# A change to a kernel

A Trainium2 kernel in raw Bass. Each change is traced through the code before it is run; then its result is given, and at the end why.

## The inputs

From the reference program:

~~~python
D_MODEL = 1024
BATCH = 1
SEQ = 512
DEPTH = 1
GRID_W = 64
CTX_LEN = 256
SSD_HEADS = 8
SSD_HEAD_DIM = 64
SSD_INNER = SSD_HEADS * SSD_HEAD_DIM
SSD_STATE = 64
SSD_GROUPS = 2
SSD_CONV = 5
SSD_XBC = SSD_INNER + 2 * SSD_GROUPS * SSD_STATE
SSD_COLS = SSD_INNER + SSD_XBC + 2 * SSD_HEADS
HG_HEADS = 4
HG_DK = 128
HG_DV = 128
HG_INNER = HG_HEADS * HG_DV
HG_COLS = 5 * HG_INNER
D_MIX = SSD_INNER + HG_INNER
IN_COLS = SSD_COLS + HG_COLS
CHUNK = 64
N_EXPERTS = 32
TOP_K = 4
D_FF = D_MODEL
SWIGLU_ALPHA = 1.702
SWIGLU_LIMIT = 7.0
MOE_BLOCK = 128
EPS = 1e-6
kernel_name = 'hybrid_ssd_hgrn2_moe_diffusion_block'
_drawn_inputs = setup_inputs
def setup_inputs(seed: int = 0) -> dict:
    key = jax.random.key(seed)
    ks = jax.random.split(key, 26)
    f32 = jnp.float32
    nrm = lambda k, shape, s: jax.random.normal(k, shape, f32) * s
    dt0 = jnp.exp(jax.random.uniform(ks[10], (DEPTH, 2, SSD_HEADS), f32, math.log(1e-3), math.log(1e-1)))
    return {
        'x': nrm(ks[0], (BATCH, SEQ, D_MODEL), 1.0),
        'c': nrm(ks[1], (BATCH, D_MODEL), 1.0),
        'ctx': nrm(ks[2], (BATCH, CTX_LEN, D_MODEL), 1.0),
        'c_ctx': nrm(ks[3], (D_MODEL,), 1.0),
        'ada_w': nrm(ks[4], (DEPTH, D_MODEL, 6 * D_MODEL), 0.5 * D_MODEL ** -0.5),
        'ada_b': nrm(ks[5], (DEPTH, 6 * D_MODEL), 0.02),
        'mix_pre_norm': 1.0 + nrm(ks[6], (DEPTH, D_MODEL), 0.02),
        'mix_post_norm': 1.0 + nrm(ks[7], (DEPTH, D_MODEL), 0.02),
        'w_in': nrm(ks[8], (DEPTH, D_MODEL, IN_COLS), D_MODEL ** -0.5),
        'w_out': nrm(ks[9], (DEPTH, D_MIX, D_MODEL), D_MIX ** -0.5),
        'ssd_conv_w': nrm(ks[11], (DEPTH, SSD_CONV, SSD_XBC), SSD_CONV ** -0.5),
        'ssd_conv_b': nrm(ks[12], (DEPTH, SSD_XBC), 0.02),
        'ssd_dt_bias': dt0 + jnp.log(-jnp.expm1(-dt0)),
        'ssd_a_log': jnp.log(jax.random.uniform(ks[13], (DEPTH, 2, SSD_HEADS), f32, 1.0, 16.0)),
        'ssd_d': 1.0 + nrm(ks[14], (DEPTH, SSD_HEADS), 0.1),
        'ssd_norm': 1.0 + nrm(ks[15], (DEPTH, SSD_INNER), 0.02),
        'hg_lb': 1.0 + nrm(ks[16], (DEPTH + 1, 2, HG_INNER), 0.1),
        'hg_norm': 1.0 + nrm(ks[17], (DEPTH, HG_INNER), 0.02),
        'ffn_pre_norm': 1.0 + nrm(ks[18], (DEPTH, D_MODEL), 0.02),
        'ffn_post_norm': 1.0 + nrm(ks[19], (DEPTH, D_MODEL), 0.02),
        'router_w': nrm(ks[20], (DEPTH, D_MODEL, N_EXPERTS), D_MODEL ** -0.5),
        'router_b': nrm(ks[21], (DEPTH, N_EXPERTS), 0.01),
        'moe_w1': nrm(ks[22], (DEPTH, N_EXPERTS, D_MODEL, 2 * D_FF), D_MODEL ** -0.5),
        'moe_b1': nrm(ks[23], (DEPTH, N_EXPERTS, 2 * D_FF), 0.02),
        'moe_w2': nrm(ks[24], (DEPTH, N_EXPERTS, D_FF, D_MODEL), D_FF ** -0.5),
        'moe_b2': nrm(ks[25], (DEPTH, N_EXPERTS, D_MODEL), 0.02),
    }
def setup_inputs(seed=0):
    import zlib
    import numpy as np
    out = dict(_drawn_inputs(seed))
    spreads = {}
    factors = {'ctx': 5.511,
     'c_ctx': 6.275,
     'mix_pre_norm': 2.938,
     'mix_post_norm': 3.113,
     'ssd_conv_b': 3.393,
     'ssd_norm': 4.904,
     'hg_lb': 8.0,
     'hg_norm': 5.884,
     'ffn_post_norm': 25.707,
     'router_b': 4.283,
     'moe_b1': 8.0,
     'moe_b2': 8.0,
     'ssd_d': 2.751}
    for name, (base, spread) in spreads.items():
        noise = np.random.default_rng([zlib.crc32(name.encode()), seed]).standard_normal(out[name].shape)
        drawn = base * np.exp(spread * noise) if base else spread * noise
        out[name] = __import__('jax').numpy.asarray(drawn.astype(out[name].dtype))
    for name, factor in factors.items():
        out[name] = (out[name] * factor).astype(out[name].dtype)
    return out
~~~

## The kernel

This version passes the check below. Parts that the changes do not touch are left out, as marked.

~~~python
from contextlib import ExitStack
import numpy as np
import concourse.bass as bass
from concourse import mybir
F32 = mybir.dt.float32
BF16 = mybir.dt.bfloat16
F16 = mybir.dt.float16
U32 = mybir.dt.uint32
ALU = mybir.AluOpType
ACT = mybir.ActivationFunctionType
AX = mybir.AxisListType.X
P = 128
D = 1024
KD = D // P
# ... lines 15 to 17 left out
NL, NCX = SEQ // P, CTX // P
NT = NL + NCX
# ... lines 20 to 23 left out
HH, HD = 4, 128
HIN = HH * HD
NE, TOPK, DFF = 32, 4, 1024
# ... lines 27 to 38 left out
CW = CONV - 4
CX0 = SEQ + 4
# ... lines 41 to 61 stand in the diff
CONVS = [4, 5, 0, 1, 2, 3]
BACK_G = [("g", t) for t in range(NL)]
BACK_Z = [("z", t) for t in range(NL)]
TAIL = [("ada", j) for j in range(4, 12)]
HDIRS = [[0], [0, 1], [0, 1], [1]]
HSUM = [0, 1, 3, 5, 6]
OUTS = [(n, t) for t in range(NL) for n in ("out0", "out1")]
UNITS = FIRST + HEAD + list(FILL.values()) + BACK1 + BACK_G + BACK_Z + OUTS
NU = {u: i for i, u in enumerate(UNITS)}
# ... lines 71 to 78 stand in the diff
CC, _o = {}, 0
for _n, _w in (("c", 16), ("mpre", 8), ("fpre", 8), ("cw", 30), ("cb", 6), ("adb", 48)):
# ... lines 81 to 100 left out
    m.append(np.eye(P, dtype=bool))
# ... lines 102 to 134 left out
def program(nc, x, ctx_in, cols, rows, w_ada, w_in, w_out, w_rt, w1, w2, bb, cf_in, cu_in, rc_in, out):
    with ExitStack() as es:
        sems = {}
        def sem(n):
            if n not in sems:
                sems[n] = es.enter_context(nc.semaphore(n))
            return sems[n]
# ... lines 142 to 145 left out
        ident, le, ge, gt, lt, ones, iota = [cf[:, i * P:(i + 1) * P] for i in range(7)]
# ... lines 147 to 157 left out
        so = sb("so", [P, 3, NL * HH])
        dts = sb("dts", [P, 5, NT, 16])
        ea = sb("ea", [P, 2, NL, HH])
# ... lines 161 to 164 left out
        arena = sb("arena", [P, ARENA])
# ... lines 166 to 171 left out
        def at(o, n, pat=None, **kw):
            v = arena[:, o:o + n]
            return v.rearrange(pat, **kw) if pat else v
        HT, W0, LA0, K0, CXR0 = take(KD * 768), take(8192), take(4096), take(4096), take(6 * CW)
        QV0, S0, T0, LB0, HN0 = take(5120), take(4096), take(5632), take(2048), take(4096)
# ... lines 177 to 180 left out
        la = at(LA0, 4096, "p (d c n) -> p d c n", d=2, c=NL)
        kk = at(K0, 4096, "p (d c n) -> p d c n", d=2, c=NL)
        lac = at(CXR0, 2048, "p (d c n) -> p d c n", d=2, c=NCX)
        kc = at(CXR0 + 2048, 2048, "p (d c n) -> p d c n", d=2, c=NCX)
        cv = at(CXR0, 6 * CW, "p (m n) -> p m n", m=6)
        qT = at(QV0, 2048, "p (h t) -> p h t", h=HH)
        vv = at(QV0 + 2048, 3072, "p (c n) -> p c n", c=NT)
        Gs = at(T0, 1024, "p (d h t) -> p d h t", d=2, h=HH)
        eG = at(T0 + 1024, 1024, "p (d h t) -> p d h t", d=2, h=HH)
        kT = at(T0 + 2048, 1024, "p (d h t) -> p d h t", d=2, h=HH)
        EE = at(T0 + 3072, 2048, "p (b w h t) -> p b w h t", b=2, w=2, h=HH)
        scr = at(T0 + 5120, 512, "p (h t) -> p h t", h=HH)
# ... lines 193 to 196 left out
        junk = at(T0 + 4096, 1024)
        lbraw = at(T0 + 2048, 2048)
        adaw = at(LA0, 16384, "p (l k n) -> p l k n", l=4, k=2)
        Wk = {r: at(o, 4096, "p (k n) -> p k n", k=2) for r, o in (("A", W0), ("B", W0 + 4096))}
        tk = at(T0 + 1024, 1024, "p (b n) -> p b n", b=2)
        dtT = at(T0 + 3072, NT * P)
        osb = la[:, 0]
        zz = at(LA0 + 2048, 2048, "p (c n) -> p c n", c=NL)
        gg = at(K0, 2048, "p (c n) -> p c n", c=NL)
        SS = at(K0 + 2048, 2048, "p (d c n) -> p d c n", d=2, c=NL)
        xs = at(S0, 3072, "p (t n) -> p t n", t=NT)
        Bt = at(S0 + 3072, 768, "p (t n) -> p t n", t=NT)
        vw = at(T0 + 1024, 1024, "p (b n) -> p b n", b=2)
        ES = at(T0, 2048, "p (b d h t) -> p b d h t", b=2, d=2, h=HH)
        ys = at(T0 + 2048, 1024, "p (b n) -> p b n", b=2)
        yt = at(T0 + 3072, 512)
        nidb, gtb, ltb = [at(S0 + 3904 + 64 * j, 64).bitcast(BF16) for j in range(3)]
        junk2 = at(T0 + 4608, 1024)
        mixT = at(QV0, 4096, "p (k t) -> p k t", k=KD)
        x1 = [at(o + 1024 * j, 1024) for o in (LA0, K0) for j in range(2)]
        x1n = [at(o, 1024) for o in (CXR0, CXR0 + 1024, 32768, 33792)]
# ... lines 218 to 225 stand in the diff
        HALVES = (3, 9)
        M0 = 40960
# ... lines 228 to 245 left out
        dg = at(CXR0, 2048, "p (c k t) -> p c k t", c=NL, k=TOPK)
# ... lines 247 to 254 left out
        rcv = {n: rc[:, s] for n, s in RC.items()}
# ... lines 256 to 275 left out
        M3 = at(T0 + 3456, NL * NE, "p (c e) -> p c e", c=NL)
        OH = at(T0 + 4000, NL * TOPK * NE, "p (c k e) -> p c k e", c=NL, k=TOPK)
        lg = at(T0 + 3584, NL * NE, "p (c e) -> p c e", c=NL)
        rt = at(T0 + 3712, KD * NE, "p (k e) -> p k e", k=KD)
        top = sb("top", [P, NL, 8])
        topi = sb("topi", [P, NL, 8], U32)
        topf = at(T0 + 3968, NL * 8, "p (c k) -> p c k", c=NL)
# ... lines 283 to 292 left out
        ps = [pall[:, b, :] for b in range(8)]
        xn_d = nc.dram_tensor("xn_d", (SEQ, D), F32, kind="Internal").ap()
        x1_d = nc.dram_tensor("x1_d", (SEQ, D), F32, kind="Internal").ap()
        yp_d = nc.dram_tensor("yp_d", (SEQ * TOPK, D), F32, kind="Internal").ap()
        g_d = nc.dram_tensor("g_d", (1, D), F32, kind="Internal").ap()
        ada_d = nc.dram_tensor("ada_d", (8, 512), F32, kind="Internal").ap()
        bp_d = nc.dram_tensor("bp_d", (3, NE, 3 * D), BF16, kind="Internal").ap()
# ... lines 300 to 307 left out
            def done(ins, s):
                ins.then_inc(sem(s), 1)
                n[s] = n.get(s, 0) + 1
                eng.wait_ge(sem(s), n[s])
# ... lines 312 to 314 left out
        def state(d, c):
            if c == (0, NL - 1)[d]:
                return vv[:, NL + d]
# ... lines 318 to 323 stand in the diff
        def _(sp):
            nc.sync.dma_start(cf[:], cf_in).then_inc(sem("consts_in"), 16)
# ... lines 326 to 329 left out
            def load(i):
                name, j = LOADS[i]
                for p in BEFORE[name, j] if i >= 4 else ():
                    sp.wait_ge(sem("unit_done"), LAST[p] + 1)
                if name == "ada":
                    b, l = j // 4, j % 4
                    src = w_ada[256 * l:256 * l + 256, 2048 * b:2048 * b + 2048]
                    to = adaw[:, l] if b == 0 else Wk[ROOM[name, j]]
                elif name == "out":
                    src = w_out[j]
                    to = W[ROOM[name, j]]
                else:
                    o, n = COL[name]
                    src = w_in[:, KD * o:KD * (o + n)]
                    to = W[ROOM[name, j]][:, :, 0:n]
                src = src.rearrange("(k p) n -> p k n", p=P) if name == "ada" else src.rearrange("p (k n) -> p k n", k=KD)
                nc.sync.dma_start(to, src).then_inc(sem(f"ada_in{i}" if i < 4 else f"w_in{ROOM[name, j]}"), 16)
                if LOADS[i - 2] in (("ada", 7), ("ada", 11)):
                    b = LOADS[i - 2][1] // 4 - 1
                    sp.wait_ge(sem("unit_read"), NU[LOADS[i - 2]] + 1)
                    for g in range(4):
                        nc.sync.dma_start(ada_d[4 * b + g:4 * b + g + 1, :], arow[32 * g:32 * g + 1, :]).then_inc(sem("ada_out"), 16)
            for b in range(NT // 2):
                load_x(b)
# ... lines 354 to 372 stand in the diff
            sp.wait_ge(sem("ada_out"), 16 * len(TAIL))
            nc.sync.dma_start(mf[:], ada_d.rearrange("a b -> (a b)")[D:3 * D].rearrange("(m p) -> p m", p=P),
                              allow_slow_non_contiguous=True).then_inc(sem("post_in"), 16)
            for h in range(2):
                nc.sync.dma_start(gw[:, h, :], ada_d.rearrange("a (q b) -> q (a b)", q=1)[:, 3 * D * h:3 * D * h + D].to_broadcast([P, D]))\
# ... lines 378 to 380 left out
            nc.sync.dma_start(pst, rows[:, o:o + 4096].rearrange("a (b n) -> a b n", b=4).to_broadcast([P, 4, D]))\
              .then_inc(sem("post_in"), 16)
            load(AT["out", 0])
            sp.wait_ge(sem("mix_turned"), NL)
            for j, o in enumerate((LA0, K0)):
# ... lines 386 to 394 left out
            def load_bias_heavy(e):
                nc.sync.dma_start(bpt[BIASH, :], bp_d[:, e, :].rearrange("r a n -> r (a n)")).then_inc(sem("biasH_in"), 16)
            def load_bias_light(e):
                nc.sync.dma_start(bpt[BIASL, :], bp_d[:, e, :].rearrange("r a n -> r (a n)")).then_inc(sem("biasL_in"), 16)
# ... lines 399 to 402 left out
            load(AT["out", 1])
            nc.sync.dma_start(rc, rc_in).then_inc(sem("rc_in"), 16)
            sp.wait_ge(sem("bias_stored"), 48)
            load_bias_heavy(FIRST_E)
            for c in range(NL):
# ... lines 408 to 411 left out
                if c == 2:
                    sp.wait_ge(sem("unit_done"), len(UNITS))
# ... lines 414 to 455 left out
            nc.sync.dma_start(gw2, g_d.to_broadcast([P, D])).then_inc(sem("res_in"), 16)
# ... lines 457 to 467 left out
        def _(pe):
            mm = nc.tensor.matmul
            tp = nc.tensor.transpose
            def unit(u):
                name, j = u
                i = AT[group(u)]
                if i < 4:
                    pe.wait_ge(sem(f"ada_in{i}"), 16)
                else:
                    pe.wait_ge(sem(f"w_in{ROOM[group(u)]}"), 16 * ROUND[group(u)])
# ... lines 478 to 481 left out
                elif FREED[u] >= 0:
                    pe.wait_ge(sem("unit_read"), FREED[u] + 1)
                if name == "ada":
                    l = j % 4
                    b = ps[BANK[u]]
                    w = adaw[:, l] if j < 4 else Wk[ROOM[u]]
# ... lines 488 to 495 left out
                w, b = W[ROOM[group(u)]], ps[BANK[u]]
# ... lines 497 to 503 left out
                if name == "ds":
                    pe.wait_ge(sem("unit_read"), NU["dt", 0] + 1)
                    for t in range(NT):
                        last = mm(b[:, t * 16:(t + 1) * 16], dtT[:, t * P:(t + 1) * P], quad[:, 16:32], start=True, stop=True)
# ... lines 508 to 514 stand in the diff
                        lhs = hT[:, k, a:a + P]
                        o, rhs = b, w[:, k, :]
# ... lines 517 to 520 left out
                    elif name in ("xl", "bl", "cl"):
                        a = dict(x=j * P, b=0, c=P)[name[0]]
                        o, lhs, rhs = b, w[:, k, a:a + P], hN[:, k, :]
                    elif name in ("xc", "bc"):
                        a = dict(x=j * P, b=0)[name[0]]
# ... lines 526 to 530 left out
            def ada_turn():
                pe.wait_ge(sem("unit_read"), 4)
                for m in range(4):
                    last = tp(ps[3][:, m * P:(m + 1) * P], arow[:, m * P:(m + 1) * P], ident)
                last.then_inc(sem("arow_turned"), 1)
            pe.wait_ge(sem("consts_in"), 32)
            def turn_x(t):
                pe.wait_ge(sem("x_normed"), t + 1)
                for h in range(2):
# ... lines 540 to 544 left out
                    for m in range(4):
                        last = tp(ps[5 + n % 2][:, m * P:(m + 1) * P], xt[:, t, (4 * h + m) * P:(4 * h + m + 1) * P], ident)
                    last.then_inc(sem("x_turned"), 1)
            for t in range(NT):
                turn_x(t)
            pe.wait_ge(sem("sc_ready"), 1)
# ... lines 551 to 557 stand in the diff
                pe.wait_ge(sem("la_ready"), c + 1)
                if c:
                    pe.wait_ge(sem("hu_read"), HSUM[c])
                for d in range(2):
                    for h in range(HH):
# ... lines 563 to 577 stand in the diff
                        pe.wait_ge(sem("level_read"), lv - 1)
                    for h in range(HH):
                        rhs = EE[:, lv % 2, 0, h, :] if L < 7 else qT[:, h, c * P:(c + 1) * P]
# ... lines 581 to 583 left out
                    if L == 0:
                        pe.wait_ge(sem("g_copied"), 2 * (c + 1))
# ... lines 586 to 591 stand in the diff
                        pe.wait_ge(sem("unit_read"), NU["v", c] + 1)
                        pe.wait_ge(sem("hkw"), HSUM[c + 1])
                        for d in HDIRS[c]:
                            for h in range(HH):
                                sl = slice(h * HD, (h + 1) * HD)
                                last = mm(ps[3 + d][:, sl], tk[:, d, sl], vv[:, c, sl], start=True, stop=True)
                            last.then_inc(sem("hu_done"), 1)
# ... lines 599 to 613 stand in the diff
                    pe.wait_ge(sem("hd_exp"), n)
                    far = 1 - t if t == d else None
# ... lines 616 to 620 left out
                    unit(back.pop(0))
                pe.wait_ge(sem("hkw"), n)
                for h in range(HH):
                    sl = slice(h * HD, (h + 1) * HD)
# ... lines 625 to 630 stand in the diff
            pe.wait_ge(sem("unit_read"), NU["ds", 0] + 1)
            for c in range(NL):
                if c >= 2:
                    pe.wait_ge(sem("o_sum"), c)
                for h in range(HH):
                    sl = slice(h * HD, (h + 1) * HD)
# ... lines 637 to 639 left out
            for u in back:
                unit(u)
# ... lines 642 to 653 left out
            for t in range(NT):
# ... lines 655 to 657 left out
                for m in range(5):
                    b = ps[3 + 2 * (t % 2)][:, m * P:(m + 1) * P] if m < 4 else ps[4 + 2 * (t % 2)][:, 0:P]
                    last = tp(b, cv[:, m, o:o + P], ident)
                last.then_inc(sem("xs_turned"), 1)
            def turn_out(n):
# ... lines 663 to 671 left out
                for m in range(4):
                    last = tp(ps[3][:, m * P:(m + 1) * P], src[:, m * P:(m + 1) * P], ident)
                last.then_inc(sem("mix_turned"), 1)
            back = BACK_G + BACK_Z[:2]
            pe.wait_ge(sem("xs_read"), NT)
            done = 0
            for n, (d, t) in enumerate(STEPS):
# ... lines 679 to 693 left out
                if t > 1 and back:
                    unit(back.pop(0))
# ... lines 696 to 1110 left out
        def _(act):
# ... lines 1112 to 1116 left out
            def read(u):
                name, j = u
                act.wait_ge(sem("unit_done"), NU[u] + 1)
                b = ps[BANK[u]]
                if name == "ada":
                    if j % 4 != 3:
                        if NU[u]:
                            act.wait_ge(sem("unit_read"), NU[u])
                        act.sem_inc(sem("unit_read"), 1)
                        return
                    if j > 3:
                        act.wait_ge(sem("arow_turned"), 1)
                    if j > 7:
                        act.wait_ge(sem("ada_out"), 16 * 4)
                    i = A(arow[:], b, ACT.Copy)
                elif name in ("ff", "fb"):
                    d = int(name == "fb")
                    i = A(kk[:, d, j, :] if j < NL else kc[:, d, j - NL, :], b, ACT.Sigmoid)
                elif name == "q":
                    i = A(qT[:, j, :], b, ACT.Silu)
                elif name == "v":
                    i = A(vv[:, j, :], b, ACT.Copy)
                elif name in ("xl", "bl", "cl", "xc", "bc"):
                    m = dict(x=j, b=4, c=5)[name[0]]
                    if CONVS.index(m) >= 2:
                        act.wait_ge(sem("conv_done"), CONVS.index(m) - 1)
                    else:
                        act.wait_ge(sem("raw_zeroed"), 1)
                    i = A(raw[:, m % 2, 2:2 + SEQ], b, ACT.Copy) if name[1] == "l" else \
                        A(raw[:, m % 2, 6 + SEQ:6 + SEQ + CTX], b[:, 0:CTX], ACT.Copy)
                elif name == "dt":
                    A(dtT[:, CTX:NT * P], b, ACT.Copy)
                    i = A(dtT[:, 0:CTX], ps[6][:, 0:CTX], ACT.Copy)
                elif name == "ds":
                    i = A(dts[:, 0].rearrange("p t n -> p (t n)"), b[:, 0:NT * 16], ACT.Copy)
                elif name == "g":
                    i = A(gg[:, j, :], b, ACT.Silu)
                else:
                    i = A(zz[:, j, :], b, ACT.Silu)
                i.then_inc(sem("unit_read"), 1)
# ... lines 1157 to 1177 left out
            for l in range(4):
                read(("ada", l))
            act.wait_ge(sem("mod_ready"), 2)
            act.wait_ge(sem("h_read"), 2 * NT)
            for k in range(KD):
                last = A(hN[:, k, :], hN[:, k, :], ACT.Identity, bias=mcol[:, k, 0:1], scale=Am[:, k, 0:1])
# ... lines 1184 to 1190 stand in the diff
                A(la[:, :, c, :], la[:, :, c, :], ACT.Ln).then_inc(sem("la_ready"), 1)
            def sums(c):
                if c:
                    act.wait_ge(sem("e_sub"), 7 * c)
                for d in range(2):
                    act.wait_ge(sem("g_done"), 2 * c + d + 1)
                    A(Gs[:, d].rearrange("p h t -> p (h t)"), ps[3 + d], ACT.Copy).then_inc(sem("g_copied"), 1)
            def level(c, L):
# ... lines 1199 to 1217 stand in the diff
                        act.wait_ge(sem("heq"), 2 * (c + 1))
                        for d in HDIRS[c]:
                            act.wait_ge(sem("hd_done"), HSUM[c] + HDIRS[c].index(d) + 1)
                            A(tk[:, d, :], ps[3 + d], ACT.Exp).then_inc(sem("hd_exp"), 1)
                    if L == 3 and c + 1 < NL:
                        log_decay(c + 1)
                    if L == 4:
                        for d in HDIRS[c]:
                            act.wait_ge(sem("hu_done"), HSUM[c] + HDIRS[c].index(d) + 1)
                            A(kk[:, d, c, :], ps[3 + d], ACT.Copy).then_inc(sem("hu_read"), 1)
# ... lines 1228 to 1238 stand in the diff
                    act.wait_ge(sem("hkw"), n - 1)
                act.wait_ge(sem("hd_done"), n + 1)
                A(tk[:, n % 2, :], ps[3], ACT.Exp).then_inc(sem("hd_exp"), 1)
                n += 1
                read(back.pop(0))
# ... lines 1244 to 1251 left out
            for m in range(4):
                while back[0] != ("xl", m):
                    read(back.pop(0))
                read(back.pop(0))
                read(back.pop(0))
                smooth(m)
            read(back.pop(0))
# ... lines 1259 to 1270 left out
            for c in range(NL):
                for h in range(HH):
                    sl = slice(h * HD, (h + 1) * HD)
                    done(A(junk2[:, sl], osb[:, c, sl], ACT.Square, accum_out=so[:, 0, c * HH + h:c * HH + h + 1]), "o_sq")
            act.wait_ge(sem("o_ms"), 1)
            A(so[:, 2], so[:, 1], ACT.Sqrt).then_inc(sem("o_rt"), 1)
            for u in BACK_G + BACK_Z[:2]:
                read(u)
# ... lines 1279 to 1295 left out
            def square_rows(c):
                for h in range(2):
                    u = (f"out{h}", c)
                    act.wait_ge(sem("unit_done"), NU[u] + 1)
                    last = A(junk2[:, 512 * h:512 * h + 512], ps[BANK[u]], ACT.Square, accum_out=so[:, 0, 2 * c + h:2 * c + h + 1])
                done(last, "r_sq")
                act.wait_ge(sem("r_ms"), NT + 2 * c + 1)
                A(ss[:, 2, c:c + 1], ss[:, 1, c:c + 1], ACT.Sqrt, scale=1.0 / D).then_inc(sem("r_rt"), 1)
# ... lines 1304 to 1439 left out
            for c in range(NL):
                act.wait_ge(sem("f_sum"), c + 1)
                A(junk3[:, 512:D], fo[:, c, 512:D], ACT.Square, accum_out=ss[:, 0, 4 + c:5 + c])
# ... lines 1443 to 1445 left out
                A(ss[:, 2, c:c + 1], ss[:, 1, c:c + 1], ACT.Sqrt, scale=1.0 / D).then_inc(sem("r_rt"), 1)
        @block.vector
        def _(v):
            tt, ts, stt, cp = nc.vector.tensor_tensor, nc.vector.tensor_scalar, nc.vector.scalar_tensor_tensor, nc.vector.tensor_copy
            done = chained(v)
            def mean(s, col, width, count):
                v.wait_ge(sem(f"{s}_sq"), count)
                done(ts(ss[:, 1, col], ss[:, 0, col], 1.0 / width, EPS, ALU.mult, ALU.add), f"{s}_ms")
# ... lines 1454 to 1457 left out
            def norm_x(t):
                mean("r", slice(t, t + 1), D, t + 1)
                done(ts(xt[:, t, :], xt[:, t, :], ss[:, 1, t:t + 1], None, ALU.mult), "x_normed")
            def store_x(t):
                for h in range(2):
# ... lines 1463 to 1465 left out
                    done(cp(to, ps[5 + (2 * t + h) % 2].rearrange("p (k t) -> p k t", k=4)), "h_read")
# ... lines 1467 to 1478 left out
            for k in range(KD):
                for s, o in ((1, hT[:, k, 0:CTX]), (0, hT[:, k, CTX:CTX + SEQ])):
                    last = ts(o, o, Am[:, k, s:s + 1], mcol[:, k, s:s + 1], ALU.mult, ALU.add)
                last.then_inc(sem("h_mod"), 1)
            v.wait_ge(sem("rows_in"), 16)
            done(tt(lbraw[:, 0:1024], lbraw[:, 0:1024], lbraw[:, 1024:2048], ALU.subtract), "mod_ready")
# ... lines 1485 to 1499 stand in the diff
                kd, ld = (kk[:, d, j], la[:, d, j]) if j < NL else (kc[:, d, j - NL], lac[:, d, j - NL])
# ... lines 1501 to 1512 stand in the diff
            def conv(m):
                cw, cb = colv[:, CC["cw"]], colv[:, CC["cb"]]
                r = raw[:, m % 2]
                done(ts(cv[:, m, :], r[:, 0:CW], cw[:, 5 * m:5 * m + 1], cb[:, m:m + 1], ALU.mult, ALU.add), "v_chain")
# ... lines 1517 to 1519 left out
            for c in range(NL):
# ... lines 1521 to 1524 left out
                def subtract(L, lv):
                    s = LEVELS[L]
# ... lines 1527 to 1532 left out
                    sh = list(gfl.shape)
                    mf, mb = gfl[:, :, s - 1:s].to_broadcast(sh), gbr[:, :, 0:1].to_broadcast(sh)
                    tt(qr, gfr, mf, ALU.subtract)
                    tt(ql, gbl, mb, ALU.subtract)
                    tt(kl, mf, gfl, ALU.subtract)
                    tt(kr, mb, gbr, ALU.subtract).then_inc(sem("e_sub"), 1)
                def multiply(L, lv):
                    s = LEVELS[L]
                    v.wait_ge(sem("e_exp"), 7 * c + L + 1)
                    kl, kr = halves(EE[:, lv % 2, 1], s)
                    fl, _ = halves(kT[:, 0], s)
                    _, br = halves(kT[:, 1], s)
                    tt(EE[:, lv % 2, 0], EE[:, lv % 2, 0], qT[:, :, cs], ALU.mult)
                    tt(kl, kl, fl, ALU.mult)
                    tt(kr, kr, br, ALU.mult).then_inc(sem("level_ready"), 1)
                def keep(L, lv):
                    v.wait_ge(sem("level_done"), lv + 1)
                    src = ps[5 + lv % 2].rearrange("p (h t) -> p h t", h=HH)
                    if L == 0:
                        ins = cp(scr, src)
                    else:
                        ins = nc.vector.copy_predicated(scr, cu[:, L - 1, :].unsqueeze(1).to_broadcast([P, HH, P]), src)
                    done(ins, "level_read")
                v.wait_ge(sem("g_copied"), 2 * (c + 1))
                subtract(0, lv)
                if c:
# ... lines 1559 to 1565 stand in the diff
                    if L < 7:
                        multiply(L, lv)
                    else:
                        v.wait_ge(sem("level_done"), lv - 1)
                        tt(EE[:, lv % 2, 1], kT[:, 0], kT[:, 1], ALU.add).then_inc(sem("level_ready"), 1)
                    if L == 1 and c:
                        v.wait_ge(sem("ho_done"), c)
                    if L:
                        keep(L - 1, lv - 1)
                    if L == 1:
                        v.wait_ge(sem("hd_done"), HSUM[c + 1])
                        for d in range(2):
                            v.wait_ge(sem("g_read"), 2 * c + d + 1)
                            cp(ea[:, d, c, :], eG[:, d, :, (P - 1, 0)[d]])
                            tt(la[:, d, c, :].rearrange("p (h t) -> p h t", h=HH), eG[:, d], qT[:, :, cs], ALU.mult).then_inc(sem("heq"), 1)
                    if L == 3:
                        for d in HDIRS[c]:
# ... lines 1583 to 1589 stand in the diff
            keep(7, lv - 1)
            done(v.memset(raw, 0.0), "raw_zeroed")
            ts(nidb, ident, -2.0 ** 100, None, ALU.mult)
            cp(gtb, gt)
            done(cp(ltb, lt), "v_chain")
# ... lines 1595 to 1601 left out
            v.wait_ge(sem("unit_read"), NU["ds", 0] + 1)
            done(tt(r0, r0, row["dtb"].unsqueeze(1).to_broadcast([P, NT, 16]), ALU.add), "v_chain")
            done(stt(t3, r0, -1.0, r0, ALU.mult, ALU.max), "dt_ready")
            done(ts(dt_, r0, 0.0, None, ALU.max), "v_chain")
            v.wait_ge(sem("hctx_done"), 2)
            for d in range(2):
                last = cp(vv[:, NL + d], ps[4 + d])
            done(last, "v_chain")
            v.wait_ge(sem("hu_read"), HSUM[NL])
            for j in range(NL - 1):
                for d, c in ((0, j), (1, NL - 1 - j)):
                    for h in range(HH):
                        sl = slice(h * HD, (h + 1) * HD)
                        last = stt(kk[:, d, c, sl], state(d, c)[:, sl], ea[:, d, c, h:h + 1], kk[:, d, c, sl], ALU.mult, ALU.add)
# ... lines 1616 to 1619 left out
            for j, m in enumerate(CONVS):
                v.wait_ge(sem("unit_read"), NU[{4: ("bc", 0), 5: ("cl", 0)}.get(m, ("xc", m))] + 1)
                conv(m)
                if j == 1:
# ... lines 1624 to 1626 left out
                    done(ts(r0, dt_, 1e-37, None, ALU.max), "dt_ready")
            for t in range(NT):
                v.wait_ge(sem("xs_turned"), t + 1)
                cp(xs[:, t, :], ps[3 + 2 * (t % 2)])
                done(cp(Bt[:, t, :], ps[4 + 2 * (t % 2)][:, 0:P]), "xs_read")
# ... lines 1632 to 1634 left out
            done(tt(tot[:, 1], r0[:, NCX:], tot[:, 1], ALU.subtract), "dt_ready")
# ... lines 1636 to 1638 left out
            def weigh(n):
# ... lines 1640 to 1642 left out
                done(tt(split(vw[:, n % 2]), split(xs[:, t]), heads(wt[:, t, 8 * d:8 * d + 8]), ALU.mult), "svw")
            def norm_o():
                v.wait_ge(sem("o_sq"), NL * HH)
                done(ts(so[:, 1], so[:, 0], 1.0 / HD, EPS, ALU.mult, ALU.add), "o_ms")
                v.wait_ge(sem("o_rt"), 1)
                done(nc.vector.reciprocal(so[:, 1], so[:, 2]), "v_chain")
            def finish_o(c):
                for h in range(HH):
                    sl = slice(h * HD, (h + 1) * HD)
                    last = stt(osb[:, c, sl], osb[:, c, sl], so[:, 1, c * HH + h:c * HH + h + 1], row["hnorm"][:, sl], ALU.mult, ALU.mult)
                done(last, "v_chain")
                v.wait_ge(sem("unit_read"), NU["g", c] + 1)
                done(tt(osb[:, c], osb[:, c], gg[:, c], ALU.mult), "mix_ready")
            def store_out(n):
                k, c = MIXES[n]
                v.wait_ge(sem("mix_turned"), n + 1)
                if k == "y":
                    last = cp(mixT[:, 0:4, c * P:(c + 1) * P], ps[3].rearrange("p (m t) -> p m t", m=4))
# ... lines 1661 to 1711 left out
            def finish_y(c):
# ... lines 1713 to 1715 left out
                v.wait_ge(sem("unit_read"), NU["z", c] + 1)
# ... lines 1717 to 1841 left out
            done(nc.vector.tensor_reduce(order, cmp, AX, ALU.add), "v_chain")
            done(ts(cm3, rcv["edges"][0:NE], order, None, ALU.is_gt), "v_chain")
            done(nc.vector.tensor_reduce(hvn, cm3, AX, ALU.add), "v_chain")
# ... lines 1845 to 1874 left out
            def swiglu(b, w, n, by=1):
# ... lines 1876 to 1878 left out
                ts(g3, u[:, :, :, 0], LIMIT, None, ALU.min).then_inc(sem("glu_ready"), by)
                ts(l3, u[:, :, :, 1], LIMIT, -LIMIT, ALU.min, ALU.max).then_inc(sem("u_read"), by)
# ... lines 1881 to 1889 left out
            done(nc.vector.tensor_reduce(gsum[:].rearrange("p c a -> p (c a)"), gate[:], AX, ALU.add), "v_chain")
            done(nc.vector.reciprocal(gsum[:], gsum[:]), "v_chain")
            done(tt(gate[:], gate[:], gsum[:].to_broadcast([P, NL, TOPK]), ALU.mult), "v_chain")
            def keep_slots(n, to, ix):
                v.wait_ge(sem("heavy_moved"), n(1, 1))
                v.wait_ge(sem("idx_ready"), n(2, 1))
                cp(to, ix).then_inc(sem("sp_ready"), 1)
                v.wait_ge(sem("sp_ready"), n(2, 1))
            def do_light(n, small, next_small, more=True):
                v.wait_ge(sem("light_moved"), n(1, 1))
                v.wait_ge(sem("idx_ready"), n(2, 2))
                cp(spL[:], ixL[:, 1:2]).then_inc(sem("sp_ready"), 1)
# ... lines 1902 to 1989 left out
        def _(pool):
# ... lines 1991 to 2020 left out
            def move_second(n, small, next_small):
# ... lines 2022 to 2029 left out
                scatter(g, spL[:, 0:1], yv[:, 0:D // g]).then_inc(sem("light_out"), 16)
# ... lines 2031 to 2086 left out
~~~

## The check

Each version is built for the chip and then run in the instruction-level simulator with its race detector on. The run must end, and the outputs must be finite and agree with the reference within bounds. A version can fail by a data race, a semaphore race, a deadlock, NaN or inf, wrong values, a read of memory that it has not written, or a refusal by the build. The simulator fills memory that was never written with NaN and refuses most reads of bytes that still belong to an earlier tile. The race detector takes semaphore waits and drains, with what follows from them, as order. Queue order serves between TensorE's matmuls and transposes, except in the row-tile case below; on another engine it does not order a compute instruction's write after an earlier compute instruction's read, whatever the distance. It also counts as data races, when nothing orders them, two engines on one PSUM bank and 32-partition quadrant, reads included; two matmuls from different row tiles of one tiling mode into one bank and quadrant; and two Pool instructions in which different Q7 cores both read or both write the same 16 partitions, the cores being counted from each operand's start partition. A wait on an engine's compute instruction covers its earlier compute instructions. Most reads of SBUF or PSUM bytes last written under another tensor's name are refused, padding included.

## Change 1, to the kernel above

~~~diff
--- before.py
+++ after.py
@@ -41,21 +41,22 @@
 COL = dict(z=(0, SIN), xs=(SIN, SIN), bcd=(2 * SIN, XBC - SIN + 2 * SH),
            q=(SSD_COLS, HIN), ff=(SSD_COLS + HIN, HIN), fb=(SSD_COLS + 2 * HIN, HIN),
            v=(SSD_COLS + 3 * HIN, HIN), g=(SSD_COLS + 4 * HIN, HIN))
-LOADS = [("ada", j) for j in range(4)] + [("q", 0), ("ff", 0), ("fb", 0), ("v", 0), ("ada", 4), ("bcd", 0), ("xs", 0)] + \
+LOADS = [("ada", j) for j in range(4)] + [("ff", 0), ("fb", 0), ("q", 0), ("v", 0), ("ada", 4), ("bcd", 0), ("xs", 0)] + \
         [("ada", j) for j in range(5, 12)] + [("g", 0), ("z", 0), ("out", 0), ("out", 1)]
 AT = {n: i for i, n in enumerate(LOADS)}
-ROOM = dict(zip(LOADS[4:], "ABCAACB" + "A" * 7 + "ABAB"))
+ROOM = dict(zip(LOADS[4:], "BCAAACB" + "A" * 7 + "ABAB"))
 ROUND = {u: 1 + sum(ROOM[p] == ROOM[u] for p in LOADS[4:AT[u]]) for u in LOADS[4:]}
 BEFORE = {u: [p for p in LOADS[4:AT[u]] if ROOM[p] == ROOM[u]][-1:] for u in LOADS[4:]}
 FIRST = [("ada", j) for j in range(4)]
-HEAD = [("q", h) for h in range(HH)] + [("ff", 0), ("fb", 0)]
+HEAD = [("ff", 0), ("fb", 0), ("q", 0), ("q", 1), ("q", 2), ("q", 3), ("ff", 1)]
+END = 7
 FILL = {(c, L): u for c, us in enumerate((
-    (("ff", 1), ("fb", 1), ("v", 0), None, ("v", 1)),
-    (("ff", 2), ("fb", 2), ("v", 2), None, ("v", 3)),
-    (("ff", 3), ("fb", 3), ("v", 4), None, ("v", 5)),
-    (("fb", 4), ("fb", 5), ("ff", 4), ("ff", 5), ("ada", 4), None, ("ada", 5)))) for L, u in enumerate(us) if u}
-FREAD = {0: 1, 1: 1, 2: 3, 3: 3, 4: 5, 6: 7}
-FDONE = {0: 2, 1: 2, 2: 4, 3: 4}
+    {0: ("fb", 1), 2: ("v", 0), 4: ("v", 1), END: ("ff", 2)},
+    {0: ("fb", 2), 2: ("v", 2), 4: ("v", 3), END: ("ff", 3)},
+    {0: ("fb", 3), 2: ("v", 4), 4: ("v", 5), END: ("fb", 4)},
+    {0: ("fb", 5), 2: ("ff", 4), 3: ("ada", 4), 4: ("ff", 5), END: ("ada", 5)})) for L, u in us.items()}
+FREAD = {0: 1, 2: 3, 3: 4, 4: 5}
+FDONE = {0: 2, 2: 4, 4: 6}
 BACK1 = [("dt", 0), ("bl", 0), ("ds", 0), ("ada", 6), ("bc", 0), ("cl", 0), ("ada", 7)]
 for _m in range(4):
     BACK1 += [("xl", _m), ("xc", _m), ("ada", 8 + _m)]
@@ -71,8 +72,7 @@
 def group(u):
     n = {"xl": "xs", "xc": "xs", "bl": "bcd", "bc": "bcd", "cl": "bcd", "dt": "bcd", "ds": "bcd"}.get(u[0], u[0])
     return u if n == "ada" else ("out", int(n[3])) if n.startswith("out") else (n, 0)
-TWO = range(NU["fb", 4], len(UNITS))
-BANK = {u: 2 * (j > 3) if n == "ada" else i % 2 if i in TWO else i % 3 for u, i in NU.items() for n, j in (u,)}
+BANK = {u: 2 * (j > 3) if n == "ada" else i % 2 for u, i in NU.items() for n, j in (u,)}
 FREED = {u: max((i for w, i in NU.items() if BANK[w] == BANK[u] and i < NU[u] - (u[1] % 4 if u[0] == "ada" else 0)), default=-1)
          for u in UNITS}
 LAST = {group(u): NU[u] for u in UNITS}
@@ -218,8 +218,8 @@
         Pmf = at(34816, NL * P, "p (c t) -> p c t", c=NL)
         pst = at(HT, 4096, "p (a n) -> p a n", a=4)
         hxT = at(QV0 + 4096, 1024, "p (k t) -> p k t", k=KD)
-        bsrc = at(LA0, 3072)
-        bparts = at(T0, 4608).bitcast(BF16).rearrange("p (r n) -> p r n", r=3)
+        bsrc = at(CXR0, D)[0:3 * NE]
+        bparts = at(CXR0 + D, 1536).bitcast(BF16)[0:3 * NE].rearrange("p (r n) -> p r n", r=3)
         ROOMS = [4096 * r for r in range(4)] + [16384, 20480, 32768, 36864, 24576, 28672]
         room = [at(o, 4096, "p (k n) -> p k n", k=4) for o in ROOMS]
         wr = [r[:, 2 * j:2 * j + 2, :] for r in room for j in range(2)]
@@ -318,6 +318,7 @@
             return kk[:, d, c - 1 + 2 * d]
         def pair(i, base=0):
             return lambda a, b: a * i + (a * base + b)
+        KEYS = (2, 7)
         SMALLS = [i < N_SMALL for i in range(N_HEAVY)] + [False]
         block = es.enter_context(nc.Block())
         @block.sync
@@ -354,19 +355,20 @@
             for i in range(4):
                 load(i)
             o = RR["snorm"]
-            load(AT["q", 0])
             load(AT["ff", 0])
             sp.wait_ge(sem("x_turned"), 2 * NT)
             nc.sync.dma_start(lbraw, rows[:, 0:2048].to_broadcast([P, 2048])).then_inc(sem("rows_in"), 16)
             load(AT["fb", 0])
+            load(AT["q", 0])
             nc.sync.dma_start(cu[:], cu_in.rearrange("p (m t) -> p m t", m=7)).then_inc(sem("post_in"), 16)
             nc.sync.dma_start(rowv[:], rows[:, o:o + NSM].to_broadcast([P, NSM])).then_inc(sem("post_in"), 16)
             sp.wait_ge(sem("unit_done"), 4)
-            nc.sync.dma_start(bsrc[0:NE, :], bb).then_inc(sem("bias_src"), 16)
+            nc.sync.dma_start(bsrc, bb.rearrange("e (j n) -> (e j) n", j=3)).then_inc(sem("bias_src"), 16)
+            load(AT["v", 0])
             sp.wait_ge(sem("bias_split"), 5)
             for r in range(3):
-                nc.sync.dma_start(bp_d[r], bparts[0:NE, r, :]).then_inc(sem("bias_stored"), 16)
-            for i in range(AT["v", 0], AT["z", 0] + 1):
+                nc.sync.dma_start(bp_d[r].rearrange("e (j n) -> (e j) n", j=3), bparts[:, r, :]).then_inc(sem("bias_stored"), 16)
+            for i in range(AT["ada", 4], AT["z", 0] + 1):
                 load(i)
             sp.wait_ge(sem("unit_done"), NU[BACK_G[-1]] + 1)
             sp.wait_ge(sem("conv_done"), len(CONVS))
@@ -508,7 +510,7 @@
                     last.then_inc(sem("unit_done"), 1)
                     return
                 for k in range(KD):
-                    if u == ("q", 0):
+                    if u == HEAD[0]:
                         pe.wait_ge(sem("h_mod"), k + 1)
                     if name in ("ff", "fb", "v", "g"):
                         a = CTX + j * P if j < NL else (j - NL) * P
@@ -551,7 +553,7 @@
             for l in range(4):
                 unit(("ada", l))
             ada_turn()
-            for u in HEAD:
+            for u in HEAD[:4]:
                 unit(u)
             lv = 0
             def sums(c):
@@ -563,15 +565,20 @@
                         sl = slice(h * HD, (h + 1) * HD)
                         last = mm(ps[3 + d][:, sl], la[:, d, c, sl], (le, ge)[d], start=True, stop=True)
                     last.then_inc(sem("g_done"), 1)
-            sums(0)
-            for c in range(NL):
+            def turn_keys(c):
                 if c:
-                    pe.wait_ge(sem("level_read"), 8 * c)
+                    pe.wait_ge(sem("kt_read"), 2 * c)
+                if c >= 2:
+                    pe.wait_ge(sem("ho_read"), c - 1)
                 for d in range(2):
                     for h in range(HH):
-                        last = tp(ps[5 + d][:, h * P:(h + 1) * P], kk[:, d, c, h * HD:(h + 1) * HD], ident)
+                        last = tp(ps[KEYS[d]][:, h * P:(h + 1) * P], kk[:, d, c, h * HD:(h + 1) * HD], ident)
                     last.then_inc(sem("kt_done"), 1)
-                pe.wait_ge(sem("kt_read"), 2 * (c + 1))
+            sums(0)
+            turn_keys(0)
+            for u in HEAD[4:]:
+                unit(u)
+            for c in range(NL):
                 for L in range(8):
                     pe.wait_ge(sem("level_ready"), lv + 1)
                     if lv >= 2:
@@ -586,6 +593,8 @@
                         pe.wait_ge(sem("g_read"), 2 * (c + 1))
                         for d in HDIRS[c]:
                             mm(ps[3 + d], (gt, lt)[d], la[:, d, c, :], start=True, stop=True).then_inc(sem("hd_done"), 1)
+                    if L == 6 and c + 1 < NL:
+                        turn_keys(c + 1)
                     if (c, L) in FILL:
                         unit(FILL[c, L])
                     if L == 3:
@@ -599,15 +608,18 @@
                     if L == 5 and c + 1 < NL:
                         sums(c + 1)
                 pe.wait_ge(sem("level_read"), lv)
+                if c + 1 < NL:
+                    pe.wait_ge(sem("kt_read"), 2 * (c + 2))
                 if c:
                     pe.wait_ge(sem("ho_read"), c)
                 for h in range(HH):
                     sl = slice(h * HD, (h + 1) * HD)
                     last = mm(ps[7][:, sl], scr[:, h, :], vv[:, c, sl], start=True, stop=True)
                 last.then_inc(sem("ho_done"), 1)
+            back = list(BACK1)
+            unit(back.pop(0))
             pe.wait_ge(sem("la_ready"), NL + 1)
             pe.wait_ge(sem("hu_read"), HSUM[NL])
-            back = list(BACK1)
             n = HSUM[NL]
             for d in range(2):
                 for t in range(NCX):
@@ -625,6 +637,7 @@
                     for t in range(NCX):
                         last = mm(ps[4 + d][:, sl], kc[:, d, t, sl], vv[:, NL + t, sl], start=t == 0, stop=t == NCX - 1)
                 last.then_inc(sem("hctx_done"), 1)
+            unit(back.pop(0))
             unit(back.pop(0))
             pe.wait_ge(sem("o_sum"), 1)
             pe.wait_ge(sem("ho_read"), NL)
@@ -1184,7 +1197,7 @@
             last.then_inc(sem("hn_mod"), 1)
             act.wait_ge(sem("mod_ready"), 3)
             A(lbr.rearrange("p d n -> p (d n)"), lbraw[:, 0:1024], ACT.Sigmoid).then_inc(sem("sc_ready"), 1)
-            for u in HEAD:
+            for u in HEAD[:3]:
                 read(u)
             def log_decay(c):
                 act.wait_ge(sem("f_ready"), 2 * (c + 1))
@@ -1199,19 +1212,26 @@
                 act.wait_ge(sem("e_sub"), 7 * c + L + 1)
                 e = EE[:, (8 * c + L) % 2].rearrange("p w h t -> p (w h t)")
                 A(e, e, ACT.Exp).then_inc(sem("e_exp"), 1)
-            log_decay(0)
-            act.wait_ge(sem("bias_stored"), 48)
-            sums(0)
-            level(0, 0)
-            for c in range(NL):
+            def grow(c):
                 if c:
                     act.wait_ge(sem("hu_done"), HSUM[c])
                 for d in range(2):
                     A(eG[:, d].rearrange("p h t -> p (h t)"), ps[3 + d], ACT.Exp).then_inc(sem("g_read"), 1)
+            log_decay(0)
+            read(HEAD[3])
+            sums(0)
+            grow(0)
+            for u in HEAD[4:6]:
+                read(u)
+            level(0, 0)
+            read(HEAD[6])
+            for c in range(NL):
+                if c == 1:
+                    act.wait_ge(sem("bias_stored"), 48)
                 for L in range(8):
                     if L + 1 < 7:
                         level(c, L + 1)
-                    for f in range(7):
+                    for f in FREAD:
                         if (c, f) in FILL and FREAD[f] == L:
                             read(FILL[c, f])
                     if L == 2:
@@ -1228,11 +1248,14 @@
                 if c + 1 < NL:
                     sums(c + 1)
                     level(c + 1, 0)
+                    grow(c + 1)
+                read(FILL[c, END])
                 act.wait_ge(sem("ho_done"), c + 1)
                 A(vv[:, c, :], ps[7], ACT.Copy).then_inc(sem("ho_read"), 1)
             act.wait_ge(sem("f_ready"), 2 * NT)
             A(lac, lac, ACT.Ln).then_inc(sem("la_ready"), 1)
             back = list(BACK1)
+            read(back.pop(0))
             n = HSUM[NL]
             for m in range(2 * NCX):
                 if m >= 2:
@@ -1485,15 +1508,13 @@
             v.wait_ge(sem("sc_ready"), 2)
             done(ts(oml, lbr, -1.0, 1.0, ALU.mult, ALU.add), "v_chain")
             def split_bias(n):
-                b, r = bsrc[0:NE, :], n // 2
+                b, r = bsrc, n // 2
                 if n == 0:
                     v.wait_ge(sem("bias_src"), 16)
                 if n % 2 == 0:
-                    done(cp(bparts[0:NE, r, :], b), "bias_split")
+                    done(cp(bparts[:, r, :], b), "bias_split")
                 else:
-                    done(tt(b, b, bparts[0:NE, r, :], ALU.subtract), "bias_split")
-            for n in range(5):
-                split_bias(n)
+                    done(tt(b, b, bparts[:, r, :], ALU.subtract), "bias_split")
             def forget(u):
                 d, j = int(u[0] == "fb"), u[1]
                 v.wait_ge(sem("unit_read"), NU[u] + 1)
@@ -1501,12 +1522,13 @@
                 done(tt(ld, kd, oml[:, d], ALU.mult), "v_chain")
                 done(tt(ld, ld, lbr[:, d], ALU.add), "v_chain")
                 done(ts(kd, ld, -1.0, 1.0, ALU.mult, ALU.add), "f_ready")
-            for u in HEAD:
-                if u[0] == "q":
-                    v.wait_ge(sem("unit_read"), NU[u] + 1)
-                    done(ts(qT[:, u[1]], qT[:, u[1]], HD ** -0.5, None, ALU.mult), "v_chain")
-                else:
-                    forget(u)
+            forget(HEAD[0])
+            forget(HEAD[1])
+            for n in range(5):
+                split_bias(n)
+            for u in HEAD[2:6]:
+                v.wait_ge(sem("unit_read"), NU[u] + 1)
+                done(ts(qT[:, u[1]], qT[:, u[1]], HD ** -0.5, None, ALU.mult), "v_chain")
             v.wait_ge(sem("post_in"), 32)
             done(nc.vector.tensor_reduce(quad[:], ident.rearrange("p (g j) -> p j g", g=4), AX, ALU.add), "v_chain")
             lv = 0
@@ -1559,7 +1581,7 @@
                     keep(7, lv - 1)
                 for d in range(2):
                     v.wait_ge(sem("kt_done"), 2 * c + d + 1)
-                    done(cp(kT[:, d].rearrange("p h t -> p (h t)"), ps[5 + d]), "kt_read")
+                    done(cp(kT[:, d].rearrange("p h t -> p (h t)"), ps[KEYS[d]]), "kt_read")
                 for L in range(8):
                     if L + 1 < 7:
                         subtract(L + 1, lv + 1)
@@ -1583,7 +1605,9 @@
                             n = HSUM[c] + HDIRS[c].index(d)
                             v.wait_ge(sem("hd_exp"), n + 1)
                             tt(tk[:, d], tk[:, d], kk[:, d, c], ALU.mult).then_inc(sem("hkw"), 1)
-                    for f in range(4):
+                    if L == 1 and (HEAD[6] if c == 0 else FILL[c - 1, END])[0] != "ada":
+                        forget(HEAD[6] if c == 0 else FILL[c - 1, END])
+                    for f in FDONE:
                         if (c, f) in FILL and FDONE[f] == L and FILL[c, f][0] != "v":
                             forget(FILL[c, f])
                     lv += 1
~~~

### Trace

1. Hunks in order.
 - LOADS/ROOM/HEAD/FILL: ff, fb, q, v load order; weight rooms B, C, A, A; seven HEAD units; one END unit per chunk; new FREAD and FDONE.
 - BANK: every non-ada unit alternates i % 2, so bank 2 leaves the general units.
 - bsrc and bparts move to CXR0, 96 partitions instead of 32.
 - KEYS = (2, 7): key transposes move from banks 5, 6 to 2, 7.
 - sync: load order; the bias DMAs reshaped.
 - PE: h_mod wait on HEAD[0]; turn_keys split out and hoisted; BACK1's first unit moved ahead of la_ready, and another unit after hctx.
 - ACT: reads split, `grow` (eG exp) hoisted, bias_stored wait moved to c == 1, END read.
 - DVE: forget order, split_bias after two forgets, kT copied from KEYS, END forget at L == 1.

2. Unit numbering. FIRST is 0..3. HEAD: ff0=4, fb0=5, q0=6, q1=7, q2=8, q3=9, ff1=10. FILL chunk 0: fb1=11, v0=12, v1=13, ff2=14. Chunk 1: fb2=15, v2=16, v3=17, ff3=18. Chunk 2: fb3=19, v4=20, v5=21, fb4=22. Chunk 3: fb5=23, ff4=24, ada4=25, ff5=26, ada5=27. BACK1: dt=28, bl=29, ds=30, ada6=31. FF 0..5, fb 0..5 and v 0..5 each appear once. Does PE issue in this order? Chunk 3 visits L 0, 2, 3, 4, 7, which matches the dictionary order.

3. ACT read order must equal unit order, since `unit_read` is one counter. Chunk c: FREAD 0→1, 2→3, 3→4, 4→5, then END after the loop. In chunk 3 that is fb5 at 1, ff4 at 3, ada4 at 4, ff5 at 5, ada5 at the end. For ada4, `j % 4 != 3`, so it waits `unit_read >= 25` and increments. Order is kept.

4. Bank reuse. Even units use bank 0, odd ones bank 1; ada 4..7 and 8..11 use 2 * True = 2; ada 0..3 use 0. FREED for ada4: max i with bank 2 and i < 25 - 0: none, so -1, unless other units hold bank 2. For ada4 the previous holders of bank 2 are the key transposes, outside FREED. Question: does ada4, at chunk 3 L == 3, overlap DVE's kT copy from bank 2? Turn_keys(3) is issued in chunk 2 L == 6, and PE waits `kt_read >= 2 * (c + 2)` = 8 at the end of chunk 2. So bank 2 is read before chunk 3 begins, closed. Ada5..7 accumulate in bank 2 until ada7, with no further key turn after c = 3. Ada0..3 use bank 0, read at unit 3, and ff0 (bank 0) has FREED 3, hence waits `unit_read` 4.

5. Bank 7: keys for d=1 and the output matmul share it. turn_keys(c+1), at chunk c L 6, waits `ho_read >= c` when c+1 >= 2, which covers the ACT copy of ho_done(c-1). At the end of chunk c, ho matmul into ps[7] waits `kt_read >= 2(c+2)`. DVE copies kT only at the start of chunk c+1: does DVE need ho_done first? DVE at chunk c+1: line `if c:` runs keep(7, lv-1), which waits level_done, then kt_done 2c+1, then copies. PE chunk c: waits `level_read >= lv` (DVE keep(7) supplies it), then kt_read, then ho. DVE's `if L == 1 and c: v.wait_ge(sem("ho_done"), c)` comes after the copy. No cycle there. But ahead of keep(7) at chunk c+1, DVE waits `g_copied >= 2(c+2)` and does subtract(0).

6. That g_copied needs ACT sums(c+1), run after ACT's L loop of chunk c, waiting e_sub >= 7(c+1) and g_done from PE's sums(c+1) at L == 5. ACT then does level(c+1, 0), which waits e_sub 7(c+1)+1, supplied by DVE subtract(0). Then grow(c+1) waits hu_done HSUM[c+1], issued at PE L == 3 of chunk c; eG reads ps[3+d].

7. What is in ps[3+d] when grow reads? sums(c+1) wrote it at L == 5, after `hu_read >= HSUM[c+1]`. The next write into ps[3+d] is hd at L == 0 behind `g_read >= 2(c+1)`, in the chunk. So grow's data is G of chunk c+1. Right. Does grow overwrite eG while DVE still reads eG? DVE at chunk c L == 1 reads eG (`ea` and `la` multiply) and increments heq. ACT at L == 2 waits `heq >= 2(c+1)` before its tk exp. So grow(c+1) comes after. tk lies at T0+1024, the same bytes as eG! `eG = at(T0 + 1024, 1024)` and `tk = at(T0 + 1024, 1024)`. tk(c) is written at L == 2, multiplied by DVE at L == 3, and read by PE's hu matmul at PE L == 3. grow(c+1) waits hu_done >= HSUM[c+1], which covers those reads (1, 3, 5 for c+1 = 1, 2, 3). The same wait stood before; c = 0 has no tk yet. Closed.

8. grow(0) runs before level(0, 0); eG and lbraw: `lbraw = at(T0 + 2048, 2048)` does not meet T0+1024..2048. kT, at T0+2048, does: DVE's kT copy comes after lbraw was read by ACT's lbr Sigmoid, ordered through sc_ready 2. EE at T0+3072 overlays lbraw's second half, read by DVE only before mod_ready. Gs at T0..T0+1024: the old bparts at T0 (4608 words) required bias_stored before sums(0); now bparts is elsewhere, so that wait goes with reason.

9. The new bias room: bsrc CXR0..+1024, bparts CXR0+1024..+2560. lac covers CXR0..+2048, kc CXR0+2048..+4096. Writers of lac/kc: forget of j >= 4, first fb4 (chunk 2 END) and ff4. kc also by ACT read of fb4 in chunk 2, after the c == 1 wait on bias_stored 48. DVE's fb4 forget follows unit_read. Closed. Does bsrc's DMA collide with an earlier tenant of CXR0? adaw starts at LA0 and spans 16384: LA0, K0 (8192), CXR0 (6*CW), QV0. With CX0 = 516 and CTX 256, CW is about 772, so 6*CW = 4632; adaw covers CXR0. Its readers are ada 0..3; sync waits `unit_done >= 4` before the DMA. ARENA tenants QV0 and K0: qT, kk writes follow unit_done.

10. bsrc shape: bb has [32, 3072] and splits as (e j) n with j=3, n=1024: 96 rows of 1024, row order regular. bparts 1536 words = 3072 bf16 per partition = 3 × 1024. bp_d[r] is [32, 3072] to (96, 1024). Partitions 0..95 on DVE, both inputs start at 0. Five split_bias steps chained by done; bias_split 5. Storage order 0, 2, 4 writes parts 0, 1, 2; sync waits 5. Later reads of bp_d wait bias_stored 48. Fine.

11. Sync deadlock check. load(v) has BEFORE q in room A: it waits unit_done LAST[q]+1 = 10 on PE (q3 = unit 9), then bias_split 5. PE's HEAD[4:] = q2, q3, ff1 precede chunk 0. Units 8, 9 need unit_read of 6, 7 from ACT. ACT: HEAD[:3] reads 4, 5, 6, then log_decay(0) waits f_ready 2, given by DVE forget(ff0), forget(fb0), both before split_bias. Then read q1, sums(0) needs PE sums(0), which waits la_ready 1. PE HEAD[:4] = ff0, fb0, q0, q1; q0 needs unit_read 5. No cycle. split_bias waits bias_src, issued before load(v). DVE then waits q units, ACT gives them. cu/rowv load before. load(q) itself: room A first use, BEFORE empty unless p; ROOM string "BCAAACB": ff=B, fb=C, q=A, v=A, ada4=A, bcd=C, xs=B. ada 5..11 all A. g A, z B, out0 A, out1 B.

12. Is W["A"] overlapped by others? W's addresses and Wk: Wk A at W0, B at W0+4096. The old rooms loaded q into A and ff into B early; those same rooms are now filled before x_turned by ff in B only, q in A after. fb into C stays after x_turned. C's place is unprinted but C's wait is kept. bcd in C waits LAST[fb] = fb5 = 23; xs in B waits LAST[ff]=26, so ada5 (A) is loaded after xs. Sync's ordered list: ada4 (waits v5, 21), bcd (23+1), xs (26+1 = ff5 done), ada5, waits ada4 done. PE ada5 at chunk 3 L 7 after ff5: fine. ada4 at L 3 needs v5's completion at chunk 2. Fine. load's `LOADS[i - 2] in ada 7/11`: i-2 logic unchanged, load indices intact. dt (bcd) needed after ada5.

13. PE cycle in chunk 3: xs's load waits ff5, ada5 queued behind it; all forward.

14. HEAD[6] ff1 forget at chunk 0 L == 1, before fb1 at FDONE 2. f_ready count must suffice: log_decay(1) at ACT L == 3 waits 4. DVE L 1 waits unit_read ff1 = 11: ACT read it before the loop. But does DVE's L == 1 stall? Chunk 0's unit fb1 read at ACT L == 1. Fine. Chunk 3's FILL: fb4 at L1, fb5 at L2, ff4 FDONE 4, ff5 FDONE 6: total f_ready 12 = 2*NT. After chunk 3, END is ada5, skipped for chunk 4 anyhow. FDONE lacks 3: ada4 there needs no forget.

15. Race: ff2's forget writes la[:,0,2] etc., while ACT log_decay(2) waits 6. turn_keys(c+1) reads kk[:, d, c+1]: who orders DVE's kk writes? PE sums(c+1) at L 5 waits la_ready c+2, after f_ready. turn_keys at L 6 follows. turn_keys(0) follows sums(0). Good. `hkw`/kk[d,c] overwritten by ACT at L 4 is the same chunk's, after transposes.

16. turn_keys' kt_read 2c wait: turn_keys(c+1) waits 2(c+1), DVE's chunk c copy. Fine. Level banks: levels at 5 + lv % 2, no longer shared with keys, so removing `level_read 8c` leaves `lv >= 2` waits `level_read lv-1`. The x transposes earlier in 5, 6: h_read by DVE before h_mod, which PE waited. Keys bank 2 for c = 0: previous user? ada 0..3 outputs bank 0, arow turn in ps[3], read before mod. Bank 7 first use.

17. ACT end of chunk: read(END) waits unit done at PE L 7, before ho_done. ACT then waits ho_done(c+1), which on PE needs kt_read from DVE chunk c+1, which needs g_copied only (done by ACT before). Level(c+1,0) precedes. kT copy overwritten: kT chunk c last read by DVE itself. But ho also waits `ho_read c`: ACT previous. Chunk 3: kt_read skipped. DVE in-order write-after-read on kT: keep(7) `done` lies between and waits on DVE, covering earlier ones.

18. PE end of END unit: ff2 = 14 needs FREED 12 (v0) read, at ACT L 3 of chunk 0. Fine. fb2 = 15 at chunk 1 L 0 needs 13 read. dt = 28 bank 0: FREED 26 read. But dt also writes ps[6] (`dtT[:, 0:CTX], ps[6]`). Moved ahead to directly after chunk 3's ho: bank 6 held level 31 (lv % 2 = 1 → ps[6]), and `level_read >= lv` = 32 precedes. ACT reads dtT into T0+3072 .. +768 words. EE overlaps: T0+3072, 2048; last readers are PE level matmuls, which ended before level_read 32; ordered to ACT through unit_done. Earlier dt read after hd_exp; now before. EE written by DVE earlier, fine.

19. Then the `unit(back.pop(0))` sites. PE pops dt, then one per hctx n (`unit(back.pop(0))` in the loop), then after hctx two. ACT reads the first, then `read(back.pop(0))` per m over 2*NCX = 4. So dt, then bl, ds, ada6, bc in four trips, then cl, ada7. PE's ds at trip 2 waits unit_read dt. Order inside the single list is unchanged on both sides. DVE waits `dts` by ds, after `raw_zeroed`: ACT's bl read waits raw_zeroed, which DVE gives after keep(7). DVE waits ds unit_read before hctx_done; PE reaches ds at trip 2; no dependence on hctx_done. ACT's `hkw >= n-1` waits DVE's hkw in unprinted lines. PE: trip's `hd_exp n` before unit, hkw after. DVE hkw for the context lies between keep(7) and the ds wait in the left-out part.

20. With ada7 ACT: `arow_turned`, then arow copy; turns on. `ds` on bank 0 (30): reads of bl from bank 1. ada6 in bank 2, no other user. raw and CXR0: cv conv writes CXR0 in DVE after lac use; unchanged.

21. Weighing. The riskiest new access is bank 7, shared by the key turn and the output matmul; `kt_read 2 * (c + 2)` and `ho_read c - 1` close it. Every traced wait is met and the counters stay in order. A pass is forecast, with residual doubt in the unprinted lines.

Verdict before the run: it passes the check (chance of passing: 72 in 100).

### Result

The version passed the check. It also gave the right result on a Trainium2 chip.

## Why change 1 passed

A near version failed with a data race:

~~~text
RaceCondition: Single-core race (core 0)
READ(arena) without proper synchronization with prior op WRITE(arena) which is DVE instruction #36, but this READ is only synchronized with DVE instructions through #32.
Prior Instruction I-4857 : DVE TensorScalarPtr out=[dt.float32@arena_set+256:[[48152, 128], [1, 512]]] in=[dt.float32@arena_set+256:[[48152, 128], [1, 512]], dt.float32@Am_set:[[16, 128], [1, 1]], dt.float32@mcol_set:[[32, 128], [1, 1]]] op0=AluOpType.mult reverse0=False op1=AluOpType.add reverse1=False apply_transpose=False is_tensor_scalar_addr=False is_scalar_tensor_tensor=False is_tensor_tensor_scan=False negate_second_output=False  update:S[h_mod]++1
[cut]
~~~

From that version to this one:

~~~diff
--- before.py
+++ after.py
@@ -511,5 +511,5 @@
                     return
                 for k in range(KD):
-                    if u == ("q", 0):
+                    if u == HEAD[0]:
                         pe.wait_ge(sem("h_mod"), k + 1)
                     if name in ("ff", "fb", "v", "g"):
@@ -1227,4 +1227,6 @@
             read(HEAD[6])
             for c in range(NL):
+                if c == 1:
+                    act.wait_ge(sem("bias_stored"), 48)
                 for L in range(8):
                     if L + 1 < 7:
~~~

The easiest place to break is the first unit that reads `hT`. The DVE modulates it in place by `last = ts(o, o, Am[:, k, s:s + 1], mcol[:, k, s:s + 1], ALU.mult, ALU.add)` and raises `h_mod` once per k. Before the change `("q", 0)` led HEAD, so its `h_mod` waits came ahead of every other unit that reads `hT`. Now `("ff", 0)` leads, and its matmuls use `lhs = hT[:, k, a:a + P]`. The line `if u == HEAD[0]:` moves the waits with the head; later units follow on the same PE queue.

The near version kept `if u == ("q", 0):`, now the third HEAD unit. Its message names the DVE write of 512 columns at arena+256, with `update:S[h_mod]++1`. That fits `hT[:, 0, CTX:CTX + SEQ]` with CTX = 256. The reader is cut off; the first printed read of those columns that runs ahead of the `h_mod` waits is the k = 0 matmul of `("ff", 0)`. The read is ordered only through DVE instruction #32, while the write is #36. The other lines that differ, ACT's `bias_stored` wait at `c == 1`, guard the bias room at CXR0 and not these columns.

The deciding rule is the check's, confirmed by the message: a cross-engine read needs a semaphore wait that covers the write. The Trainium skill's architecture overview agrees: engines run in parallel and synchronize only through semaphores. The passing version also gave the right result on a chip; no chip run of the near version is shown.

The trace in hindsight. The forecast was right. Steps 4 to 7 and 11 closed the moved banks, the eG/tk overlay and the load order. The near failure's point was never tested for its own sake: `h_mod` is listed in step 1 and only assumed in step 16.

Step 5, "then kt_done 2c+1", is false: at chunk c+1 the waits are 2c+3 and 2c+4. Step 7 keeps the code's index in the same way: the hd write that follows grow(c+1) is in chunk c+1 and waits `g_read` 2(c+2). Step 17, "which needs g_copied only", is false: `keep(7, lv - 1)` also waits `level_done`, and the copies wait `kt_done`.

Step 9 guessed CW near 772; the message's partition stride 48152 less the other takes, 43520, leaves 4632 = 6 × 772. Steps 9, 12, 16 and 19 rested partly on left-out lines; the pass settles those doubts for the checker.

To carry over. When a change reorders the units on a queue, find every wait tied to the former first unit by name, and check that the new first reader of the shared buffer carries it.
